# A change to a kernel

A Trainium2 kernel in Tile. Each change is traced through the code before it is run; then its result is given, and at the end why.

## The inputs

From the reference program:

~~~python
D_MODEL = 1024
BATCH = 1
SEQ = 1024
DEPTH = 2
GRID_W = 64
HEAD_DIM = 64
BLOCK = 128
A_HEADS = 8
A_KV = 2
B_HEADS = 8
B_KV = 2
WINDOW = 128
C_HEADS = 16
NA_ROWS = 8
NA_COLS = 16
MEM_LEN = 256
M_HEADS = 4
M_HEAD_DIM = 128
MEM_W = M_HEADS * M_HEAD_DIM
REL_BUCKETS = 32
REL_MAX_DIST = 128
ROPE_THETA = 10000.0
EPS = 1e-6
MIX_EVEN = A_HEADS * HEAD_DIM + B_HEADS * HEAD_DIM + MEM_W
MIX_ODD = C_HEADS * HEAD_DIM + MEM_W
SPLIT_EVEN = [A_HEADS * HEAD_DIM, A_KV * HEAD_DIM, A_KV * HEAD_DIM,
              B_HEADS * HEAD_DIM, B_KV * HEAD_DIM, B_KV * HEAD_DIM,
              MEM_W, MIX_EVEN]
SPLIT_ODD = [C_HEADS * HEAD_DIM, C_HEADS * HEAD_DIM, C_HEADS * HEAD_DIM,
             MEM_W, MIX_ODD]
IN_EVEN = sum(SPLIT_EVEN)
IN_ODD = sum(SPLIT_ODD)
N_EVEN = (DEPTH + 1) // 2
N_ODD = DEPTH // 2
kernel_name = "hybrid_grid_encoder_block"
_drawn_inputs = setup_inputs
def setup_inputs(seed: int = 0) -> dict:
    key = jax.random.key(seed)
    ks = jax.random.split(key, 16)
    f32 = jnp.float32
    nrm = lambda k, shp: jax.random.normal(k, shp, dtype=f32)
    return {
        "x": nrm(ks[0], (BATCH, SEQ, D_MODEL)),
        "mem": nrm(ks[1], (BATCH, MEM_LEN, D_MODEL)),
        "norm_gain": 1.0 + 0.05 * nrm(ks[2], (DEPTH, D_MODEL)),
        "mem_norm_gain": 1.0 + 0.05 * nrm(ks[3], (D_MODEL,)),
        "w_in_even": nrm(ks[4], (N_EVEN, D_MODEL, IN_EVEN)) * D_MODEL ** -0.5,
        "w_out_even": nrm(ks[5], (N_EVEN, MIX_EVEN, D_MODEL)) * MIX_EVEN ** -0.5,
        "q_norm_a": 1.0 + 0.05 * nrm(ks[6], (N_EVEN, HEAD_DIM)),
        "k_norm_a": 1.0 + 0.05 * nrm(ks[7], (N_EVEN, HEAD_DIM)),
        "sink_b": 0.5 * nrm(ks[8], (N_EVEN, B_HEADS)),
        "rel_bias": 0.5 * nrm(ks[9], (REL_BUCKETS, B_HEADS)),
        "w_in_odd": nrm(ks[10], (N_ODD, D_MODEL, IN_ODD)) * D_MODEL ** -0.5,
        "w_out_odd": nrm(ks[11], (N_ODD, MIX_ODD, D_MODEL)) * MIX_ODD ** -0.5,
        "rpb_c": 0.5 * nrm(ks[12], (N_ODD, C_HEADS, 2 * NA_ROWS - 1, 2 * NA_COLS - 1)),
        "w_mem_kv": nrm(ks[13], (DEPTH, D_MODEL, 2 * MEM_W)) * D_MODEL ** -0.5,
        "final_norm_gain": 1.0 + 0.05 * nrm(ks[14], (D_MODEL,)),
    }
def setup_inputs(seed=0):
    import zlib
    import numpy as np
    out = dict(_drawn_inputs(seed))
    spreads = {}
    factors = {'norm_gain': 5.645,
     'mem_norm_gain': 8.0,
     'q_norm_a': 8.0,
     'k_norm_a': 8.0,
     'sink_b': 8.0,
     'rel_bias': 3.356}
    for name, (base, spread) in spreads.items():
        noise = np.random.default_rng([zlib.crc32(name.encode()), seed]).standard_normal(out[name].shape)
        drawn = base * np.exp(spread * noise) if base else spread * noise
        out[name] = __import__('jax').numpy.asarray(drawn.astype(out[name].dtype))
    for name, factor in factors.items():
        out[name] = (out[name] * factor).astype(out[name].dtype)
    return out
~~~

## The kernel

This version passes the check below. Parts that the changes do not touch are left out, as marked.

~~~python
from contextlib import ExitStack, contextmanager
import concourse.bass as bass
import concourse.tile as tile
import numpy as np
from concourse import mybir
F32 = mybir.dt.float32
F32R = mybir.dt.float32r
I32 = mybir.dt.int32
AF = mybir.ActivationFunctionType
OP = mybir.AluOpType
AX = mybir.AxisListType
PSUM = bass.MemoryType.PSUM
DRAM = bass.MemoryType.DRAM
T = 1024
D = 1024
KT = 8
MEM = 256
EPS = 1e-6
NEG = -1e30
UNIT = 4
E_QA, E_KA, E_VA, E_QB, E_KB, E_VB, E_QM, E_G = 0, 4, 5, 6, 10, 11, 12, 16
O_Q, O_K, O_V, O_QM, O_G = 0, 8, 16, 24, 28
TC = dict(schedule_with_timeline_sim=True)
class Trunk:
    def __init__(self, tc, io):
        self.tc = tc
        self.nc = tc.nc
        self.io = io
        self.n = 0
        self.bufs = {}
        self.late = []
    def name(self, base):
        self.n += 1
        return f"{base}_{self.n}"
    def st(self, tag, shape, dtype=F32, bufs=None, pool=None):
        pool = pool or self.ph
        return pool.tile(list(shape), dtype, name=self.name(tag), tag=tag, bufs=bufs or self.bufs.get(tag, 1))
    def ps(self, tag, shape=(128, 512)):
        return self.pp.tile(list(shape), F32, name=self.name(tag), tag="p_" + tag, bufs=self.bufs["p_" + tag])
    def tiny(self, n=16):
        return self.st("st", [128, n], pool=self.base, bufs=6)
    @contextmanager
    def phase(self, name, wsplit, **bufs):
        self.bufs = bufs
        self.wsplit = wsplit
        with self.tc.tile_pool(name=name, bufs=1, reuse_waits="tile") as self.ph, \
                self.tc.tile_pool(name=name + "_ps", bufs=1, space=PSUM, reuse_waits="tile") as self.pp:
            yield
    def copy(self, out, in_, scale=1.0):
        self.nc.scalar.activation(out, in_, AF.Copy, scale=scale)
    def split(self, h, l, src):
        self.copy(h, src)
        self.nc.vector.tensor_tensor(l, src, h, op=OP.subtract)
    def flip(self, outs_ins):
        for o, i in outs_ins:
            self.nc.tensor.transpose(o, i, self.ident)
    def wunit(self, src):
        nc = self.nc
        raw = self.st("wraw", [128, UNIT * 128], pool=self.base, bufs=4)
        nc.sync.dma_start(raw, src)
        h = self.st("wh", [128, UNIT, 128], F32R, pool=self.base, bufs=4)
        l = self.st("wl", [128, UNIT, 128], F32R, pool=self.base, bufs=4)
        hf, lf = (t.rearrange("p a b -> p (a b)") for t in (h, l))
        if self.wsplit[0] == "act":
            self.copy(hf, raw)
        else:
            nc.gpsimd.tensor_scalar(hf, raw, 1.0, 1.0, op0=OP.mult, op1=OP.mult)
        (nc.gpsimd if self.wsplit[1] == "pool" else nc.vector).tensor_tensor(lf, raw, hf, op=OP.subtract)
        return h, l
    def project(self, w, nts, moving, cols, sinks, units=tuple(range(KT // UNIT))):
        nc = self.nc
        acc = [[self.ps("pj") for _ in cols] for _ in nts]
        for u in units:
            ws = [self.wunit(w[nt, :, u * UNIT * 128:(u + 1) * UNIT * 128]) for nt in nts]
            for k in range(UNIT):
                for (h, l), row in zip(ws, acc):
                    for i, (s, m) in enumerate(((h, 0), (h, 1), (l, 0))):
                        for a, (c, n) in zip(row, cols):
                            nc.tensor.matmul(a[:, :n], s[:, k, :], moving(u * UNIT + k, c, n)[m],
                                             start=(u == units[0] and k == 0 and i == 0),
                                             stop=(u == units[-1] and k == UNIT - 1 and i == 2))
        for row, sink in zip(acc, sinks):
            for a, (c, n) in zip(row, cols):
                sink(a, c, n)
    def tokens(self, w, nt, sink, natural=False):
        nc = self.nc
        def moving(kt, c, n):
            if natural:
                r = c // 64
                return tuple(t[kt].rearrange("p (b r c) -> p r b c", b=8, r=16)[:, r:r + n // 64] for t in self.h)
            return tuple(t[kt][:, c:c + n] for t in self.h)
        cols = [(0, 512), (512, 512)]
        if self.bufs["p_pj"] > 1:
            return self.project(w, [nt], moving, cols, [sink])
        ws = [self.wunit(w[nt, :, u * UNIT * 128:(u + 1) * UNIT * 128]) for u in range(KT // UNIT)]
        for c, n in cols:
            a = self.ps("pj")
            for kt in range(KT):
                h, l = ws[kt // UNIT]
                mh, ml = moving(kt, c, n)
                for i, (s, m) in enumerate(((h, mh), (h, ml), (l, mh))):
                    nc.tensor.matmul(a[:, :n], s[:, kt % UNIT, :], m, start=(kt == 0 and i == 0),
                                     stop=(kt == KT - 1 and i == 2))
            sink(a, c, n)
    def rsqrt(self, v, shape):
        nc = self.nc
        ti = self.st("rq_i", shape, I32, pool=self.base, bufs=2)
        y = self.st("rq_y", shape, pool=self.base, bufs=2)
        t = self.st("rq_t", shape, pool=self.base, bufs=2)
        nc.vector.tensor_scalar(ti, v.bitcast(I32), 1, None, op0=OP.arith_shift_right)
        nc.vector.tensor_scalar(y.bitcast(I32), ti, -1, 0x5F3759DF, op0=OP.mult, op1=OP.add)
        for _ in range(3):
            nc.vector.tensor_tensor(t, y, y, op=OP.mult)
            nc.vector.scalar_tensor_tensor(t, t, -0.5, v, op0=OP.mult, op1=OP.mult)
            nc.vector.scalar_tensor_tensor(y, t, 1.5, y, op0=OP.add, op1=OP.mult)
        return y
    def squares(self, srcs):
        for s in srcs:
            n = s.shape[-1]
            sq = self.st("sq", [128, 512])[:, :n]
            self.nc.scalar.activation(sq, s, AF.Square)
            yield sq
    def rstd_rows(self, parts, count, nb):
        nc = self.nc
        ss = self.ps("ss")
        for i, a in enumerate(parts):
            for b in range(nb):
                nc.tensor.matmul(ss[:, b:b + 1], a[:, b * 128:(b + 1) * 128], self.inv_d,
                                 start=(i == 0 and b == 0), stop=(i == count - 1), skip_group_check=True)
        v = self.st("rq_v", [128, nb], pool=self.base, bufs=2)
        nc.vector.tensor_scalar(v, ss[:, :nb], EPS, None, op0=OP.add)
        y = self.rsqrt(v, [128, nb])
        p = self.ps("tr")
        self.flip((p[:, b * 128:(b + 1) * 128], y[:, b:b + 1].to_broadcast([128, 128])) for b in range(nb))
        return p[:, :nb * 128]
    def norm_split(self, src, rows, gain, h, l):
        n = rows.shape[-1]
        hn = self.st("hn", [128, 512])
        self.nc.vector.scalar_tensor_tensor(hn[:, :n], src, self.gain[:, gain:gain + 1], rows,
                                            op0=OP.mult, op1=OP.mult)
        self.split(h, l, hn[:, :n])
    def q_pair(self, w, nt, natural=False):
        nc = self.nc
        q0, q1 = (self.st("q", [128, T], F32R) for _ in range(2))
        def sink(p, c, n):
            self.copy(q0[0:64, c:c + n], p[0:64, :n], 0.125)
            self.copy(q1[64:128, c:c + n], p[64:128, :n], 0.125)
            nc.vector.scalar_tensor_tensor(q0[64:128, c:c + n], p[0:64, :n], 0.125, q0[0:64, c:c + n],
                                           op0=OP.mult, op1=OP.subtract)
            nc.vector.scalar_tensor_tensor(q1[0:64, c:c + n], p[64:128, :n], 0.125, q1[64:128, c:c + n],
                                           op0=OP.mult, op1=OP.subtract)
        self.tokens(w, nt, sink, natural)
        return q0, q1
    def k_pair(self, w, nt, natural=False):
        nc = self.nc
        kh = [self.st("k", [128, T], F32R) for _ in range(2)]
        kl = [self.st("k", [128, T], F32R) for _ in range(2)]
        def sink(p, c, n):
            for i in range(2):
                s = slice(64 * i, 64 * i + 64)
                self.copy(kh[i][s, c:c + n], p[s, :n])
                nc.vector.tensor_tensor(kl[i][s, c:c + n], p[s, :n], kh[i][s, c:c + n], op=OP.subtract)
        self.tokens(w, nt, sink, natural)
        for i in range(2):
            s, o = slice(64 * i, 64 * i + 64), slice(64 - 64 * i, 128 - 64 * i)
            nc.sync.dma_start(kh[i][o, :].bitcast(F32), kh[i][s, :].bitcast(F32))
            nc.sync.dma_start(kl[i][o, :].bitcast(F32), kl[i][s, :].bitcast(F32))
        return [(kh[i], kl[i]) for i in range(2)]
    def pair_tokens(self, w, nts, sinks):
        nc = self.nc
        ws = [[self.wunit(w[nt, :, u * UNIT * 128:(u + 1) * UNIT * 128]) for nt in nts] for u in range(KT // UNIT)]
        for c in (0, 512):
            acc = [self.ps("pj") for _ in nts]
            for kt in range(KT):
                mh, ml = (t[kt][:, c:c + 512] for t in self.h)
                for a, (h, l) in zip(acc, ws[kt // UNIT]):
                    for i, (s, m) in enumerate(((h, mh), (h, ml), (l, mh))):
                        nc.tensor.matmul(a, s[:, kt % UNIT, :], m, start=(kt == 0 and i == 0),
                                         stop=(kt == KT - 1 and i == 2))
            for a, sink in zip(acc, sinks):
                sink(a, c, 512)
    def v_pair(self, w, nt, natural=False):
        sink, v = self.v_sink()
        self.tokens(w, nt, sink, natural)
        return v
    def v_sink(self):
        nc = self.nc
        v = self.st("v", [128, 8, 2, 128], F32R)
        def sink(p, c, n):
            vt = self.st("vt", [128, 512])
            self.copy(vt, p)
            q = self.ps("pj")
            self.flip((q[:, b * 128:(b + 1) * 128], vt[:, b * 128:(b + 1) * 128]) for b in range(4))
            o = v[:, c // 128:c // 128 + 4, :, :]
            qv = q.rearrange("p (b h d) -> p b h d", b=4, h=2)
            self.copy(o[:, :, :, 0:64], qv)
            nc.vector.tensor_tensor(o[:, :, :, 64:128], qv, o[:, :, :, 0:64], op=OP.subtract)
        return sink, v
    def gate(self, w, nt):
        nc = self.nc
        sg = self.st("sg", [128, T])
        def sink(p, c, n):
            nc.scalar.activation(sg[:, c:c + n], p[:, :n], AF.Tanh, scale=0.5)
            nc.vector.scalar_tensor_tensor(sg[:, c:c + n], sg[:, c:c + n], 1.0, p[:, :n], op0=OP.add, op1=OP.mult)
        self.tokens(w, nt, sink)
        return sg
    def gated(self, w, nt, y, dst):
        sg = self.gate(w, nt)
        self.nc.vector.tensor_tensor(y, y, sg, op=OP.mult)
        self.nc.sync.dma_start(dst, y)
    def p_parts(self, tr, n):
        nc = self.nc
        ph = self.st("ph", [128, 512], F32R)
        pl = self.st("pl", [128, 512], F32R)
        self.copy(ph[:, :n], tr[:, :n])
        nc.vector.tensor_tensor(pl[:, :n], tr[:, :n], ph[:, :n], op=OP.subtract)
        return ph[:, :n], pl[:, :n]
    def mem_kv(self, w, mem, dst):
        nc = self.nc
        def moving(kt, c, n):
            return tuple(t[:, kt, :] for t in mem)
        for h in range(4):
            kv = self.st("mkv", [128, 4, MEM], F32R)
            def ksink(p, c, n, kv=kv):
                self.split(kv[:, 0, :], kv[:, 1, :], p[:, :n])
            def vsink(p, c, n, kv=kv):
                vt = self.st("vt", [128, 512])
                self.copy(vt[:, :n], p[:, :n])
                q = self.ps("pj")
                self.flip((q[:, b * 128:(b + 1) * 128], vt[:, b * 128:(b + 1) * 128]) for b in range(2))
                self.split(kv[:, 2, :], kv[:, 3, :], q[:, :MEM])
            for nt, sink in ((h, ksink), (4 + h, vsink)):
                self.project(w, [nt], moving, [(0, MEM)], [sink])
            nc.scalar.dma_start(dst[h], kv.bitcast(F32))
    def mem_q(self, w, nt):
        qh, ql = (self.st("q", [128, T], F32R) for _ in range(2))
        def sink(p, c, n):
            self.split(qh[:, c:c + n], ql[:, c:c + n], p[:, :n])
        self.tokens(w, nt, sink)
        return qh, ql
    def mem_att(self, q, kvd):
        nc = self.nc
        scale = 128.0 ** -0.5
        qh, ql = q
        kv = self.load("mk", kvd, (128, 4, MEM))
        kh, kl = kv[:, 0, :], kv[:, 1, :]
        vh, vl = (kv[:, i, :].rearrange("p (c d) -> p c d", c=2) for i in (2, 3))
        y = self.st("yb", [128, T])
        wide = "p_sa" in self.bufs
        nb = 4 if wide else 2
        for g in range(2):
            pt = self.st("P", [128, 4, MEM])
            st = self.tiny()
            for i in range(0, 4, nb):
                s = self.ps("sa", (128, T)) if wide else self.ps("s")
                for b in range(nb):
                    q = slice((g * 4 + i + b) * 128, (g * 4 + i + b + 1) * 128)
                    o = s[:, b * MEM:(b + 1) * MEM]
                    nc.tensor.matmul(o, qh[:, q], kh, start=True, stop=False)
                    nc.tensor.matmul(o, qh[:, q], kl, start=False, stop=False)
                    nc.tensor.matmul(o, ql[:, q], kh, start=False, stop=True)
                nc.vector.tensor_reduce(st[:, i:i + nb], s.rearrange("p (b k) -> p b k", b=nb), axis=AX.X, op=OP.max)
                nc.vector.tensor_scalar(st[:, 4 + i:4 + i + nb], st[:, i:i + nb], -scale, None, op0=OP.mult)
                for b in range(nb):
                    nc.scalar.activation(pt[:, i + b, :], s[:, b * MEM:(b + 1) * MEM], AF.Exp, scale=scale,
                                         bias=st[:, 4 + i + b:5 + i + b], accum_out=st[:, 8 + i + b:9 + i + b])
                nc.vector.reciprocal(st[:, 12 + i:12 + i + nb], st[:, 8 + i:8 + i + nb])
                for b in range(nb):
                    nc.gpsimd.tensor_scalar(pt[:, i + b, :], pt[:, i + b, :], st[:, 12 + i + b:13 + i + b], 0.5,
                                            op0=OP.mult, op1=OP.mult)
            o = self.ps("pv")
            for c in range(2):
                tr = self.ps("tr")
                self.flip((tr[:, b * 128:(b + 1) * 128], pt[:, b, c * 128:(c + 1) * 128]) for b in range(4))
                ph, pl = self.p_parts(tr, 512)
                nc.tensor.matmul(o, vh[:, c, :], ph, start=(c == 0), stop=False)
                nc.tensor.matmul(o, vh[:, c, :], pl, start=False, stop=False)
                nc.tensor.matmul(o, vl[:, c, :], ph, start=False, stop=(c == 1))
            self.copy(y[:, g * 512:(g + 1) * 512], o)
        return y
    def band_rows(self):
        nc = self.nc
        rb = self.st("rb", [32, 8])
        nc.scalar.dma_start(rb, self.io["rel_bias"])
        oh = self.st("rt1", [128, 512])[:32]
        nc.scalar.dma_start(oh, self.io["c_onehot"])
        mk = self.st("rt2", [128, 512])[:8]
        nc.scalar.dma_start(mk, self.io["c_band"])
        p = self.ps("tr")
        nc.tensor.matmul(p[:8, :], rb, oh, start=True, stop=True)
        ext = self.st("rqn", [128, 512])[:8]
        nc.vector.tensor_tensor(ext, p[:8, :], mk, op=OP.add)
        z = self.dr.tile([8, 128, 512], F32, name="band_rows")
        nc.scalar.dma_start(z, ext[:, None, :].to_broadcast([8, 128, 512]))
        return z
    def window_pair(self, qs, ks, v, kv, band, h0, sink, y):
        nc = self.nc
        kh, kl = ks
        bias = self.st("bias", [128, 2, 384])
        for i in range(2):
            b = band[h0 + i]
            src = bass.AP(tensor=b.tensor, offset=b.offset + 255 - 128, ap=[[511, 128], [1, 384]])
            nc.sync.dma_start(bias[:, i, :], src)
        for g in range(4):
            st = self.tiny(24)
            nm, sm, es, r, d = (st[:, 4 * j:4 * j + 4] for j in range(1, 6))
            pts = []
            o = self.ps("pv")
            ov = o.rearrange("p (h b q) -> p h b q", h=2, b=2)
            spans = []
            for b in range(2):
# ... lines 312 to 315 left out
                spans.append((lo, hi, n))
                s = self.ps("sa", (128, 2, 512))
                pt = self.st("P", [128, 2, 384])
                for i in range(2):
                    q = qs[i][:, blk * 128:(blk + 1) * 128]
                    nc.tensor.matmul(s[:, i, :n], q, kh[:, lo * 128:hi * 128], start=True, stop=False)
                    nc.tensor.matmul(s[:, i, :n], q, kl[:, lo * 128:hi * 128], start=False, stop=True)
                    nc.vector.tensor_tensor_reduce(pt[:, i, :n], s[:, i, :n], bias[:, i, bo:bo + n], op0=OP.add,
                                                   op1=OP.max, scale=1.0, scalar=sink[:, h0 + i:h0 + i + 1],
                                                   accum_out=st[:, 2 * b + i:2 * b + i + 1])
                pts.append(pt)
            nc.vector.tensor_scalar(nm, st[:, 0:4], -1.0, None, op0=OP.mult)
            nc.vector.tensor_tensor(d.rearrange("p (b i) -> p b i", b=2), nm.rearrange("p (b i) -> p b i", b=2),
                                    sink[:, None, h0:h0 + 2].to_broadcast([128, 2, 2]), op=OP.add)
# ... lines 330 to 338 left out
            for b in range(2):
                n = spans[b][2]
                for i in range(2):
                    j = 2 * b + i
                    nc.gpsimd.tensor_scalar(pts[b][:, i, :n], pts[b][:, i, :n], r[:, j:j + 1], 0.5,
                                            op0=OP.mult, op1=OP.mult)
            todo = [(b, c) for b in range(2) for c in range(spans[b][0], spans[b][1])]
            for t in range(0, len(todo), 2):
# ... lines 347 to 359 left out
            for i in range(2):
# ... lines 361 to 363 left out
                nc.vector.tensor_tensor(dst, a, b, op=OP.add)
    def rope_tables(self):
        nc, io = self.nc, self.io
        self.tabs = {}
        for k in "kq":
            g = self.st("g2", [128, 2, 64])
            nc.scalar.dma_start(g, io[f"g_{k}"].to_broadcast([128, 2, 64]))
            self.tabs[k] = []
            for nm, j in (("c_cos", 0), ("c_sin", 1)):
                t = self.st(nm + k, [128, 8, 64])
                nc.scalar.dma_start(t, io[nm])
                nc.vector.scalar_tensor_tensor(t, t, 0.125 if k == "q" else 1.0,
                                               g[:, j:j + 1, :].to_broadcast([128, 8, 64]), op0=OP.mult, op1=OP.mult)
                self.tabs[k].append(t)
    def rope_sink(self, tables, dup, dsts):
        nc = self.nc
        cg, sg = tables
        def sink(p, c, n):
            hf = c // 512
            raw = self.st("raw", [128, 512])
            self.copy(raw, p)
            tk = self.ps("tr")
            self.flip((tk[:, b * 128:(b + 1) * 128], raw[:, b * 128:(b + 1) * 128]) for b in range(4))
            t1 = self.st("rt1", [128, 512])
            ss = self.st("rss", [128, 8])
            nc.scalar.activation(t1, tk, AF.Square)
            nc.vector.tensor_reduce(ss, t1.rearrange("p (a d) -> p a d", d=64), axis=AX.X, op=OP.add)
            nc.vector.tensor_scalar(ss, ss, 1.0 / 64, EPS, op0=OP.mult, op1=OP.add)
            y = self.rsqrt(ss, [128, 8])
            qn = self.st("rqn", [128, 512])
            nc.vector.tensor_tensor(qn.rearrange("p (a d) -> p a d", d=64), tk.rearrange("p (a d) -> p a d", d=64),
                                    y[:, :, None].to_broadcast([128, 8, 64]), op=OP.mult)
            bs = slice(hf * 4, hf * 4 + 4)
            u = self.st("rt2", [128, 512])
            q4, t4, u4 = (x.rearrange("p (b h d) -> p b h d", b=4, h=2) for x in (qn, t1, u))
            nc.gpsimd.tensor_tensor(t4, q4, cg[:, bs, None, :].to_broadcast([128, 4, 2, 64]), op=OP.mult)
            for a in range(4):
                o, i = a * 16, (a ^ 1) * 16
                nc.vector.tensor_tensor(u4[:, :, :, o:o + 16], q4[:, :, :, i:i + 16],
                                        sg[:, bs, None, o:o + 16].to_broadcast([128, 4, 2, 16]), op=OP.mult)
            nc.vector.tensor_tensor(t1, t1, u, op=OP.add)
            parts = [self.st("rp", [128, 4, 2, 2, 64], F32R) for _ in range(2 if dup else 1)]
            if dup:
                ph, pl = parts
                self.copy(ph[:, :, :, 0, :], t4)
                self.copy(ph[:, :, :, 1, :], t4)
                for e in range(2):
                    nc.vector.tensor_tensor(pl[:, :, :, e, :], t4, ph[:, :, :, e, :], op=OP.subtract)
            else:
                ph = parts[0]
                self.copy(ph[:, :, :, 0, :], t4)
                nc.vector.tensor_tensor(ph[:, :, :, 1, :], t4, ph[:, :, :, 0, :], op=OP.subtract)
            def back():
                for j, part in enumerate(parts):
                    for h in range(2):
                        b4 = self.ps("tr")
                        self.flip((b4[:, b * 128:(b + 1) * 128],
                                   part.bitcast(F32)[:, b, h].rearrange("p a d -> p (a d)")) for b in range(4))
                        o = self.st("so", [128, 512], F32R)
                        self.copy(o, b4)
                        nc.sync.dma_start(dsts[h * len(parts) + j][:, c:c + n], o.bitcast(F32))
            self.late.append(back)
            if len(self.late) > 1:
                self.late.pop(0)()
        return sink
    def load(self, tag, src, shape=(128, T)):
        t = self.st(tag, shape, F32R)
        self.nc.sync.dma_start(t.bitcast(F32), src)
        return t
    def global_head(self, q, ks, v, kv, y, p0):
        nc = self.nc
        kh, kl = ks
# ... lines 436 to 464 left out
    def offset_table(self):
        nc = self.nc
        rpb = self.io["rpb_c"]
        t = self.dr.tile([16, 3, 8, 31, 8], F32, name="offsets")
        z = self.st("rt2", [128, 512])[:, :248]
        nc.vector.memset(z, 0.0)
        flat = t.rearrange("h k c d e -> (h k c d e)").rearrange("(p a n) -> p a n", p=128, a=3)
        nc.scalar.dma_start(flat, z[:, None, :].to_broadcast([128, 3, 248]))
        for kb in range(3):
            for c in range(8):
                o = 8 * (kb - 1) - c + 15
                nc.scalar.dma_start(t[:, kb, c, 8:23, :], rpb[:, :, o:o + 8])
        return t
    def near_bias(self, table, h0):
        nc = self.nc
        u = self.st("u", [128, 2, 3, 128])
        for r in range(16):
            src = table[h0:h0 + 2, :, :, 15 - r:31 - r, :].rearrange("h k c d e -> c h k (d e)")
            nc.sync.dma_start(u[r * 8:r * 8 + 8], src)
        bm = self.st("bm", [128, 2, 5, 128])
        for i in range(2):
            nc.gpsimd.tensor_tensor(bm[:, i, 1:4, :], u[:, i], self.cmask[:, 1:4, :], op=OP.add)
            nc.gpsimd.tensor_tensor(bm[:, i, 0, :], u[:, i, 0], self.cmask[:, 0, :], op=OP.add)
            nc.gpsimd.tensor_tensor(bm[:, i, 4, :], u[:, i, 2], self.cmask[:, 4, :], op=OP.add)
        return bm
    def near_head(self, q, ks, v, i, bm, y):
# ... lines 491 to 493 left out
        pts = {}
        acc = [self.ps("pv") for _ in range(2)]
        def values(j):
            b0, b1 = max(0, j - 1), min(8, j + 2)
            tr = self.ps("tr")
            self.flip((tr[:, (b - b0) * 128:(b - b0 + 1) * 128], pts[b][:, (j - b + 1) * 128:(j - b + 2) * 128])
                      for b in range(b0, b1))
            parts = self.p_parts(tr, (b1 - b0) * 128)
            for part in parts:
                for a in range(2):
                    lo, hi = max(b0, 4 * a), min(b1, 4 * a + 4)
                    if lo < hi:
                        nc.tensor.matmul(acc[a][:, (lo - 4 * a) * 128:(hi - 4 * a) * 128], v[:, j, i, :],
                                         part[:, (lo - b0) * 128:(hi - b0) * 128],
                                         start=(part is parts[0] and j == (0, 3)[a]),
                                         stop=(part is parts[1] and j == (4, 7)[a]), skip_group_check=True)
        def close(a):
            bt = self.st("bt", [64, 512])
            self.copy(bt, acc[a][64:128, :])
            nc.vector.tensor_tensor(y[p0:p0 + 64, a * 512:(a + 1) * 512], acc[a][0:64, :], bt, op=OP.add)
        for b in range(8):
            lo, hi = max(0, b - 1), min(8, b + 2)
            n = (hi - lo) * 128
            s = self.ps("s")
            qb = q[:, b * 128:(b + 1) * 128]
            nc.tensor.matmul(s[:, :n], qb, kh[:, lo * 128:hi * 128], start=True, stop=False)
            nc.tensor.matmul(s[:, :n], qb, kl[:, lo * 128:hi * 128], start=False, stop=True)
            pt = self.st("pn", [128, 384])
            st = self.tiny()
# ... lines 523 to 525 left out
            nc.vector.tensor_tensor_reduce(o.rearrange("p (k e) -> p k e", e=128),
                                           s[:, :n].rearrange("p (k e) -> p k e", e=128), bias,
                                           op0=OP.add, op1=OP.max, scale=1.0, scalar=NEG, accum_out=st[:, 0:1])
            nc.vector.tensor_scalar(st[:, 1:2], st[:, 0:1], -1.0, None, op0=OP.mult)
            nc.scalar.activation(o, o, AF.Exp, bias=st[:, 1:2], accum_out=st[:, 2:3])
            nc.vector.reciprocal(st[:, 3:4], st[:, 2:3])
            nc.gpsimd.tensor_scalar(o, o, st[:, 3:4], 0.5, op0=OP.mult, op1=OP.mult)
            pts[b] = pt
            if b:
# ... lines 535 to 538 left out
        close(1)
    def out_project(self, w, ysrc, order, res, done):
        nc = self.nc
        for hf in range(2):
            c0 = hf * 512
            parts = {}
            for u in order:
                for k in range(u * UNIT, (u + 1) * UNIT):
                    yr = self.st("yr", [128, 512])
                    nc.sync.dma_start(yr, ysrc[k][:, c0:c0 + 512])
                    h, l = (self.st("yq", [128, 512], F32R) for _ in range(2))
                    self.split(h, l, yr)
                    parts[k] = (h, l)
            xs = []
            acc = []
            def sink(p, c, n):
                nt = len(xs)
                r = self.st("res", [128, 512])
                nc.sync.dma_start(r, res[nt][:, c0:c0 + 512])
                x = self.st("x", [128, 512])
                nc.vector.tensor_tensor(x, p, r, op=OP.add)
                sq = self.st("sq" if nt else "acc", [128, 512])
                nc.scalar.activation(sq, x, AF.Square)
                if 0 < nt < 7:
                    nc.gpsimd.tensor_tensor(acc[0], acc[0], sq, op=OP.add)
                else:
                    acc.append(sq)
                xs.append(x)
            for nt in range(0, 8, 2):
                self.project(w, [nt, nt + 1], lambda kt, c, n: parts[kt], [(0, 512)], [sink, sink], units=order)
            done(hf, xs, acc)
    def build(self):
        nc, tc, io = self.nc, self.tc, self.io
        with ExitStack() as ctx:
            E = ctx.enter_context
            self.dr = E(tc.tile_pool(name="dr", bufs=1, space=DRAM))
            self.base = E(tc.tile_pool(name="base", bufs=1))
            self.hp = E(tc.tile_pool(name="hp", bufs=1))
            def new_h():
                self.h = [[self.st("H", [128, T], F32R, pool=self.hp, bufs=16) for _ in range(KT)] for _ in range(2)]
            self.ident = self.st("ident", [128, 128], pool=self.base)
            nc.scalar.dma_start(self.ident, io["c_ident"])
            self.gain = self.st("gain", [128, 32], pool=self.base)
            nc.scalar.dma_start(self.gain, io["gains"])
            self.inv_d = self.st("inv_d", [128, 1], pool=self.base)
            nc.vector.memset(self.inv_d, 1.0 / D)
            def dram(n, name, shape=(128, T)):
                return [self.dr.tile(list(shape), F32, name=f"{name}{k}") for k in range(n)]
            yd = [dram(12, f"y{l}_") for l in range(2)]
            memd = dram(2, "memn", (128, KT, MEM))
            kvd = [dram(4, f"kv{l}_", (128, 4, MEM)) for l in range(2)]
            x1d = dram(8, "x1_")
            qd, kd = dram(8, "qa"), dram(4, "ka")
            vd = dram(1, "va", (128, 8, 2, 128))[0]
            we, wo = io["w_e"], io["w_o"]
            with self.phase("prep", ("act", "pool"), p_pj=3, p_tr=3, p_ss=2, vt=2, raw=2, rp=2, so=3, mkv=2, sq=2, hn=2,
                            rt1=2, rt2=2, rqn=2, rss=2):
                mem = [self.st("mem", [128, KT, MEM], F32R, bufs=2) for _ in range(2)]
                outer = self.ph
                with tc.tile_pool(name="start", bufs=1, reuse_waits="tile") as self.ph:
                    xs = [[self.st("x", [128, 512], bufs=16) for _ in range(KT)] for _ in range(2)]
                    for hf in range(2):
                        for kt in range(KT):
                            nc.sync.dma_start(xs[hf][kt], io["xT"][kt, :, hf * 512:(hf + 1) * 512])
                    ms = self.st("m", [128, KT, MEM])
                    nc.scalar.dma_start(ms, io["memT"])
                    new_h()
                    for hf in range(2):
                        c = slice(hf * 512, (hf + 1) * 512)
                        rows = self.rstd_rows(self.squares(xs[hf]), KT, 4)
                        for kt in range(KT):
                            self.norm_split(xs[hf][kt], rows, kt, self.h[0][kt][:, c], self.h[1][kt][:, c])
                    rows = self.rstd_rows(self.squares(ms[:, kt, :] for kt in range(KT)), KT, 2)
                    for kt in range(KT):
                        self.norm_split(ms[:, kt, :], rows, 16 + kt, mem[0][:, kt, :], mem[1][:, kt, :])
                    for d, t in zip(memd, mem):
                        nc.scalar.dma_start(d, t.bitcast(F32))
                with tc.tile_pool(name="rope", bufs=1, reuse_waits="tile") as self.ph:
                    self.rope_tables()
                    vs, v = self.v_sink()
                    self.pair_tokens(we, [E_KA, E_VA], [self.rope_sink(self.tabs["k"], True, kd), vs])
                    nc.sync.dma_start(vd, v.bitcast(F32))
                    for j in range(4):
                        self.tokens(we, E_QA + j, self.rope_sink(self.tabs["q"], False, qd[2 * j:2 * j + 2]))
                        if j == 0:
                            self.mem_kv(io["w_mem0"], mem, kvd[0])
                    while self.late:
                        self.late.pop(0)()
                    band = self.band_rows()
                    offs = self.offset_table()
                self.ph = outer
            with self.phase("l0", ("pool", "dve"), q=4, k=4, mk=1, v=2, P=5, ph=3, pl=3, sg=1, yb=3, bt=2, vt=1, bias=2,
                            p_sa=2, p_tr=2, p_pv=1, p_pj=1):
                self.even(we, qd, kd, vd, kvd[0], band, yd[0])
            with self.phase("out0", ("pool", "dve"), yq=28, yr=3, res=2, x=10, acc=2, hn=2, mkv=1, vt=1, p_ss=1, p_pj=4, p_tr=2):
                def done(hf, xs, acc):
                    if hf == 0:
                        new_h()
                    for kt in range(KT):
                        nc.sync.dma_start(x1d[kt][:, hf * 512:(hf + 1) * 512], xs[kt])
                    rows = self.rstd_rows(acc, 2, 4)
                    for kt in range(KT):
                        c = slice(hf * 512, (hf + 1) * 512)
                        self.norm_split(xs[kt], rows, 8 + kt, self.h[0][kt][:, c], self.h[1][kt][:, c])
                self.out_project(io["w_oe"], yd[0], (2, 0, 1), io["xT"], done)
                mem = [self.load("mem%d" % i, memd[i], (128, KT, MEM)) for i in range(2)]
                self.mem_kv(io["w_mem1"], mem, kvd[1])
            with self.phase("l1", ("pool", "dve"), q=4, k=5, mk=1, v=2, P=2, pn=6, ph=3, pl=3, sg=1, yb=2, bt=2, vt=2,
                            p_s=2, p_tr=2, p_pv=2, p_pj=2):
                self.odd(wo, kvd[1], offs, yd[1])
            with self.phase("out1", ("pool", "dve"), yq=34, yr=4, res=2, x=14, acc=2, sq=1, p_ss=1, p_pj=4, p_tr=2):
                def done(hf, xs, acc):
                    rows = self.rstd_rows(acc, 2, 4)
                    for kt in range(KT):
                        nc.vector.scalar_tensor_tensor(xs[kt], xs[kt], self.gain[:, 24 + kt:25 + kt], rows,
                                                       op0=OP.mult, op1=OP.mult)
                        nc.sync.dma_start(io["out"][kt, :, hf * 512:(hf + 1) * 512], xs[kt])
                self.out_project(io["w_oo"], yd[1], (2, 0, 1), x1d, done)
    def even(self, w, qd, kd, vd, kvd, band, yd):
        nc = self.nc
        sink = self.st("sink", [128, 8])
        nc.sync.dma_start(sink, self.io["sink_b"].to_broadcast([128, 8]))
        va = self.load("v", vd, (128, 8, 2, 128))
        mq = self.mem_q(w, E_QM)
        for j in range(4):
            kv = j // 2
            if j % 2 == 0:
                ka = [self.load("k", kd[kv * 2 + i]) for i in range(2)]
            y = self.st("yb", [128, T])
            for i in range(2):
                q = self.load("q", qd[2 * j + i])
                self.global_head(q, ka, va, kv, y, 64 * i)
            self.gated(w, E_G + j, y, yd[j])
            if j == 3:
                kb = self.k_pair(w, E_KB, True)
                vb = self.v_pair(w, E_VB, True)
                qb = self.q_pair(w, E_QB, True)
            y = self.mem_att(mq, kvd[j])
            if j < 3:
                mq = self.mem_q(w, E_QM + j + 1)
            self.gated(w, E_G + 8 + j, y, yd[8 + j])
        for j in range(4):
            y = self.st("yb", [128, T])
            self.window_pair(qb, kb[j // 2], vb, j // 2, band, 2 * j, sink, y)
            if j < 3:
                qb = self.q_pair(w, E_QB + j + 1, True)
            self.gated(w, E_G + 4 + j, y, yd[4 + j])
    def odd(self, w, kvd, offs, yd):
        nc = self.nc
        self.cmask = self.st("cmask", [128, 5, 128])
        nc.sync.dma_start(self.cmask, self.io["c_near"])
        def qkv(j):
            return self.near_bias(offs, 2 * j), self.k_pair(w, O_K + j), self.v_pair(w, O_V + j), self.q_pair(w, O_Q + j)
        mq = self.mem_q(w, O_QM)
        for h in range(4):
            y = self.mem_att(mq, kvd[h])
            if h < 3:
                mq = self.mem_q(w, O_QM + h + 1)
            else:
                now = qkv(0)
            self.gated(w, O_G + 8 + h, y, yd[8 + h])
        for j in range(8):
            bm, ks, v, q = now
            y = self.st("yb", [128, T])
            for i in range(2):
                self.near_head(q[i], ks[i], v, i, bm, y)
            self.gated(w, O_G + j, y, yd[j])
            if j < 7:
                now = qkv(j + 1)
def _perm():
    t = np.arange(T).reshape(16, 8, 8)
    return t.transpose(1, 0, 2).reshape(-1)
def _constants():
# ... lines 712 to 738 left out
    m = np.zeros((128, 5, 128), bool)
    for i, (b, k) in enumerate(((7, 6), (3, 2), (3, 3), (3, 4), (0, 1))):
        cq, ck = 8 * b + cc, 8 * k + cc
        cs = np.clip(cq - 8, 0, 48)
# ... lines 743 to 745 left out
def _tiles(w):
    k, n = w.shape
    return np.ascontiguousarray(w.reshape(k // 128, 128, n // 128, 128).transpose(2, 1, 0, 3)).reshape(n // 128, 128, -1)
def layout(i):
# ... lines 750 to 762 left out
    d["w_mem0"] = _tiles(a["w_mem_kv"][0])
    d["w_mem1"] = _tiles(a["w_mem_kv"][1])
# ... lines 765 to 771 left out
def kernel(**inputs):
# ... lines 773 to 776 left out
    io = {k: nc.dram_tensor(k, v.shape, mybir.dt.from_np(v.dtype), kind="ExternalInput").ap() for k, v in arrays.items()}
    io["out"] = nc.dram_tensor("out", (8, 128, T), F32, kind="ExternalOutput").ap()
# ... lines 779 to 786 left out
~~~

## The check

Each version is built for the chip and then run in the instruction-level simulator with its race detector on. The run must end, and the outputs must be finite and agree with the reference within bounds. A version can fail by a data race, a semaphore race, a deadlock, NaN or inf, wrong values, a read of memory that it has not written, or a refusal by the build. The simulator fills memory that was never written with NaN and refuses most reads of bytes that still belong to an earlier tile. Tile gives a tile its slot at its first write; tiles of one tag take their slots in the order in which the code first writes them, while other ready work may be reordered; a deadlock over slots is found when the kernel is built.

## Change 1, to the kernel above

~~~diff
--- before.py
+++ after.py
@@ -40,10 +40,10 @@
     def tiny(self, n=16):
         return self.st("st", [128, n], pool=self.base, bufs=6)
     @contextmanager
-    def phase(self, name, wsplit, **bufs):
+    def phase(self, name, wsplit, side="left", **bufs):
         self.bufs = bufs
         self.wsplit = wsplit
-        with self.tc.tile_pool(name=name, bufs=1, reuse_waits="tile") as self.ph, \
+        with self.tc.tile_pool(name=name, bufs=1, reuse_waits="tile", side=side) as self.ph, \
                 self.tc.tile_pool(name=name + "_ps", bufs=1, space=PSUM, reuse_waits="tile") as self.pp:
             yield
     def copy(self, out, in_, scale=1.0):
@@ -166,19 +166,19 @@
             nc.sync.dma_start(kh[i][o, :].bitcast(F32), kh[i][s, :].bitcast(F32))
             nc.sync.dma_start(kl[i][o, :].bitcast(F32), kl[i][s, :].bitcast(F32))
         return [(kh[i], kl[i]) for i in range(2)]
-    def pair_tokens(self, w, nts, sinks):
-        nc = self.nc
-        ws = [[self.wunit(w[nt, :, u * UNIT * 128:(u + 1) * UNIT * 128]) for nt in nts] for u in range(KT // UNIT)]
-        for c in (0, 512):
-            acc = [self.ps("pj") for _ in nts]
-            for kt in range(KT):
-                mh, ml = (t[kt][:, c:c + 512] for t in self.h)
-                for a, (h, l) in zip(acc, ws[kt // UNIT]):
-                    for i, (s, m) in enumerate(((h, mh), (h, ml), (l, mh))):
-                        nc.tensor.matmul(a, s[:, kt % UNIT, :], m, start=(kt == 0 and i == 0),
-                                         stop=(kt == KT - 1 and i == 2))
-            for a, sink in zip(acc, sinks):
-                sink(a, c, 512)
+    def pair_weights(self, w, nts):
+        return [[self.wunit(w[nt, :, u * UNIT * 128:(u + 1) * UNIT * 128]) for nt in nts] for u in range(KT // UNIT)]
+    def pair_tokens(self, ws, c, sinks):
+        nc = self.nc
+        acc = [self.ps("pj") for _ in sinks]
+        for kt in range(KT):
+            mh, ml = (t[kt][:, c:c + 512] for t in self.h)
+            for a, (h, l) in zip(acc, ws[kt // UNIT]):
+                for i, (s, m) in enumerate(((h, mh), (h, ml), (l, mh))):
+                    nc.tensor.matmul(a, s[:, kt % UNIT, :], m, start=(kt == 0 and i == 0),
+                                     stop=(kt == KT - 1 and i == 2))
+        for a, sink in zip(acc, sinks):
+            sink(a, c, 512)
     def v_pair(self, w, nt, natural=False):
         sink, v = self.v_sink()
         self.tokens(w, nt, sink, natural)
@@ -215,11 +215,11 @@
         self.copy(ph[:, :n], tr[:, :n])
         nc.vector.tensor_tensor(pl[:, :n], tr[:, :n], ph[:, :n], op=OP.subtract)
         return ph[:, :n], pl[:, :n]
-    def mem_kv(self, w, mem, dst):
+    def mem_kv(self, w, mem, dst, *heads):
         nc = self.nc
         def moving(kt, c, n):
             return tuple(t[:, kt, :] for t in mem)
-        for h in range(4):
+        for h in heads:
             kv = self.st("mkv", [128, 4, MEM], F32R)
             def ksink(p, c, n, kv=kv):
                 self.split(kv[:, 0, :], kv[:, 1, :], p[:, :n])
@@ -231,7 +231,7 @@
                 self.split(kv[:, 2, :], kv[:, 3, :], q[:, :MEM])
             for nt, sink in ((h, ksink), (4 + h, vsink)):
                 self.project(w, [nt], moving, [(0, MEM)], [sink])
-            nc.scalar.dma_start(dst[h], kv.bitcast(F32))
+            nc.sync.dma_start(dst[h], kv.bitcast(F32))
     def mem_q(self, w, nt):
         qh, ql = (self.st("q", [128, T], F32R) for _ in range(2))
         def sink(p, c, n):
@@ -591,42 +591,47 @@
             qd, kd = dram(8, "qa"), dram(4, "ka")
             vd = dram(1, "va", (128, 8, 2, 128))[0]
             we, wo = io["w_e"], io["w_o"]
-            with self.phase("prep", ("act", "pool"), p_pj=3, p_tr=3, p_ss=2, vt=2, raw=2, rp=2, so=3, mkv=2, sq=2, hn=2,
-                            rt1=2, rt2=2, rqn=2, rss=2):
+            with self.phase("prep", ("act", "pool"), "right", p_pj=3, p_tr=3, p_ss=2, vt=2, raw=3, rp=3, so=4, mkv=2,
+                            sq=2, hn=3, rt1=3, rt2=2, rqn=2, rss=3, v=1):
                 mem = [self.st("mem", [128, KT, MEM], F32R, bufs=2) for _ in range(2)]
                 outer = self.ph
-                with tc.tile_pool(name="start", bufs=1, reuse_waits="tile") as self.ph:
-                    xs = [[self.st("x", [128, 512], bufs=16) for _ in range(KT)] for _ in range(2)]
-                    for hf in range(2):
+                with tc.tile_pool(name="start", bufs=1, reuse_waits="tile") as start:
+                    xs = [[self.st("x", [128, 512], pool=start, bufs=16) for _ in range(KT)] for _ in range(2)]
+                    ms = self.st("m", [128, KT, MEM], pool=start)
+                    new_h()
+                    def load_half(hf):
                         for kt in range(KT):
                             nc.sync.dma_start(xs[hf][kt], io["xT"][kt, :, hf * 512:(hf + 1) * 512])
-                    ms = self.st("m", [128, KT, MEM])
-                    nc.scalar.dma_start(ms, io["memT"])
-                    new_h()
-                    for hf in range(2):
+                    def norm_half(hf):
                         c = slice(hf * 512, (hf + 1) * 512)
                         rows = self.rstd_rows(self.squares(xs[hf]), KT, 4)
                         for kt in range(KT):
                             self.norm_split(xs[hf][kt], rows, kt, self.h[0][kt][:, c], self.h[1][kt][:, c])
+                    load_half(0)
+                    norm_half(0)
+                    ws = self.pair_weights(we, [E_KA, E_VA])
+                    load_half(1)
+                    self.rope_tables()
+                    nc.sync.dma_start(ms, io["memT"])
+                    vs, v = self.v_sink()
+                    sinks = [self.rope_sink(self.tabs["k"], True, kd), vs]
+                    self.pair_tokens(ws, 0, sinks)
+                    norm_half(1)
+                    self.pair_tokens(ws, 512, sinks)
+                    nc.sync.dma_start(vd, v.bitcast(F32))
                     rows = self.rstd_rows(self.squares(ms[:, kt, :] for kt in range(KT)), KT, 2)
                     for kt in range(KT):
                         self.norm_split(ms[:, kt, :], rows, 16 + kt, mem[0][:, kt, :], mem[1][:, kt, :])
                     for d, t in zip(memd, mem):
-                        nc.scalar.dma_start(d, t.bitcast(F32))
-                with tc.tile_pool(name="rope", bufs=1, reuse_waits="tile") as self.ph:
-                    self.rope_tables()
-                    vs, v = self.v_sink()
-                    self.pair_tokens(we, [E_KA, E_VA], [self.rope_sink(self.tabs["k"], True, kd), vs])
-                    nc.sync.dma_start(vd, v.bitcast(F32))
-                    for j in range(4):
-                        self.tokens(we, E_QA + j, self.rope_sink(self.tabs["q"], False, qd[2 * j:2 * j + 2]))
-                        if j == 0:
-                            self.mem_kv(io["w_mem0"], mem, kvd[0])
-                    while self.late:
-                        self.late.pop(0)()
-                    band = self.band_rows()
-                    offs = self.offset_table()
-                self.ph = outer
+                        nc.sync.dma_start(d, t.bitcast(F32))
+                for j in range(4):
+                    self.tokens(we, E_QA + j, self.rope_sink(self.tabs["q"], False, qd[2 * j:2 * j + 2]))
+                    if j == 0:
+                        band = self.band_rows()
+                        offs = self.offset_table()
+                    self.mem_kv(io["w_mem0"], mem, kvd[0], j)
+                while self.late:
+                    self.late.pop(0)()
             with self.phase("l0", ("pool", "dve"), q=4, k=4, mk=1, v=2, P=5, ph=3, pl=3, sg=1, yb=3, bt=2, vt=1, bias=2,
                             p_sa=2, p_tr=2, p_pv=1, p_pj=1):
                 self.even(we, qd, kd, vd, kvd[0], band, yd[0])
@@ -642,7 +647,7 @@
                         self.norm_split(xs[kt], rows, 8 + kt, self.h[0][kt][:, c], self.h[1][kt][:, c])
                 self.out_project(io["w_oe"], yd[0], (2, 0, 1), io["xT"], done)
                 mem = [self.load("mem%d" % i, memd[i], (128, KT, MEM)) for i in range(2)]
-                self.mem_kv(io["w_mem1"], mem, kvd[1])
+                self.mem_kv(io["w_mem1"], mem, kvd[1], 0, 1, 2, 3)
             with self.phase("l1", ("pool", "dve"), q=4, k=5, mk=1, v=2, P=2, pn=6, ph=3, pl=3, sg=1, yb=2, bt=2, vt=2,
                             p_s=2, p_tr=2, p_pv=2, p_pj=2):
                 self.odd(wo, kvd[1], offs, yd[1])
~~~

### Trace

1. The diff, in order.
 - `phase` gains `side`, which goes to the SBUF pool only.
 - `pair_tokens` is split into `pair_weights` and a per-half `pair_tokens(ws, c, sinks)`. Tags wraw, wh, wl and p_pj.
 - `mem_kv` takes `*heads`, and its store moves from `nc.scalar` to `nc.sync`.
 - The prep phase gets side "right" and new counts: raw=3, rp=3, so=4, hn=3, rt1=3, rss=3, v=1.
 - Pool "start" is now bound to `start`, so only x and m live in it. The "rope" pool is gone.
 - Loads, norms, rope tables and the K/V projection are interleaved inside "start". Q projections and `mem_kv` heads follow it.
 - The out0 call passes heads 0, 1, 2, 3.

2. Weights. `pair_weights` makes KT // UNIT = 2 units for 2 nts, so 4 wraw, 4 wh and 4 wl, each with bufs=4. Between it and `pair_tokens(ws, 512, sinks)` come `load_half(1)`, `rope_tables`, `v_sink`, the first half and `norm_half(1)`. None of these calls `wunit`. The next `wunit` is in `tokens(we, E_QA)`, after the last matmul on `ws`. No slot cycle here.

3. Is h written before each use? `pair_tokens(ws, 0, sinks)` reads `t[kt][:, 0:512]`, which `norm_half(0)` writes. `pair_tokens(ws, 512, sinks)` reads columns 512:1024, written by `norm_half(1)` just before. `self.h` is set by `new_h()` ahead of both. Each xs half is loaded before its norm. ms is loaded before its `squares`. `tokens` for Q comes after both halves. All reads have writers.

4. PSUM. p_pj=3, p_tr=3 and p_ss=2 make 8 banks of 2 KiB, the whole of PSUM, as before. In `pair_tokens` two accumulators are live. The V sink takes a third p_pj for its transpose while p is still only read by `self.copy(vt, p)`. Three slots suffice. In `mem_kv` one accumulator and one q are live. `norm_half(1)` holds one p_tr until its 8 `scalar_tensor_tensor` reads end, and nothing in those reads needs another p_tr. Closed.

5. rp with 3 slots. Does the late `back` form a cycle? K half 0 writes two parts (slots 0, 1) and appends `back`. K half 1 writes ph into slot 2, and pl needs slot 0. Slot 0 is released by the transposes of the first `back`, which is traced after pl. Those transposes read data already complete. Their p_tr tiles follow only tk in tag order, and tk of half 1 is freed by the Square and the qn multiply. The `so` copy and its DMA need nothing of pl. Ready work may go ahead of the waiting pl subtract, so this resolves. With 2 slots the waiting part would have been ph itself, so the new count is looser. The Q sinks write one part each: a middle trip holds the previous part and the new one.

6. `mem_kv` per head. Head j reads `w_mem0[j]` and `w_mem0[4 + j]` and writes `kvd[0][j]` for j = 0..3. All four are written before `even` loads `kvd[j]`. mkv=2, and each kv is released by its store. In out0 the four heads are named explicitly. The move to `nc.sync` changes only the queue, and the dependency on the DRAM tile is still tracked. `memd` stores have the split writes of `mem` before them.

7. band and offs. `band_rows` uses rb, rt1, rt2, rqn and one p_tr, and `offset_table` uses rt2. `self.late` may hold a `back` whose part is in rp. It holds no rt tile, because `back` reads only `parts`. Both DRAM tables are written before l0 and l1 read them. Closed.

8. Does the SBUF fit, now that prep absorbs what "rope" held while "start" is open? Bytes per partition:
 - base: wraw, wh, wl = 3 × 4 × 2048 = 24576; ident 512; gain 128; st 6 × 96 = 576; rq tags 4 × 2 × 32 = 256; inv_d 4. Sum 26052.
 - hp: 16 × 4096 = 65536.
 - start: x 16 × 2048 = 32768; m 8 × 256 × 4 = 8192. Sum 40960.
 - prep: mem 2 × 8192 = 16384; vt 4096; raw 6144; rp 3 × 4096 = 12288; so 8192; mkv 2 × 4096 = 8192; sq 4096; hn 6144; rt1 6144; rt2 4096; rqn 4096; v 8192; g2 512; four tables 4 × 2048 = 8192; rss 96; rb 32. Sum 96896.
 Together 26052 + 65536 + 40960 + 96896 = 229444 bytes, about 224.1 KiB before any padding. The Trainium skill's SBUF page gives 224 KiB active and about 208 KiB usable (212992 bytes) after the DMA scratch. The total is 16452 bytes above the usable figure.

9. Could the sum avoid being simultaneous? "start" is nested inside the prep phase, so both pools are open together, and `side` moves prep to the other end without shrinking it. Suppose tags first used after "start" closes, mkv 8192 and rb 32, were counted only later. The rest is 221220 bytes, still 8228 above 212992. The tags raw, rp, so, rt1, rt2, rqn, vt, v and the tables are all written by the K/V projection inside "start".

10. Is the accounting consistent with the old code? The old start stage was 16384 (mem) + 40960 + sq 4096 + hn 4096 = 65536 above base and hp. The old rope stage held about 58.5 KiB plus mem. These two never coexisted, so both fit with room. out0 sums to yq 56 + yr 6 + res 4 + x 20 + acc 4 + sq 2 + hn 4 + mem0 and mem1 16 + mkv 4 + vt 2 = 118 KiB, plus 91588 bytes of base and hp: 212420 bytes, just under 212992. The same arithmetic therefore admits the largest fully printed phase and rejects the new prep.

11. The `side` keyword of `tile_pool` is not used elsewhere in the printed code, and the Trainium skill does not say how pools are placed. Left-out lines (`_constants`, `layout`, `kernel`, `global_head`, `window_pair`, `near_head`) do not enter the prep sum.

12. Weighing. Data flow, weight slots, PSUM banks, rp rotation and DRAM tables close. The space total does not: prep and "start", open together over base and hp, ask for about 224 KiB against 208 KiB. This would be met at pool allocation, before any simulation. The remaining doubt is whether the builder places by narrower lifetimes than whole pools. The forecast is a refusal by the build for lack of SBUF space.

Verdict before the run: the build refuses it (chance of passing: 15 in 100).

### Result

The version was refused by the build.

~~~text
ValueError: Not enough space for pool "start" with 40 kb per partition, max_allocated=0 in MemoryType.SB. There was 23.75 kb per partition left
  Pool allocated at kernel.py:598
  line 785, in kernel: Trunk(tc, io).build()
  line 572, in build: with ExitStack() as ctx:
~~~

## Trying a fix

Step 8 holds: "start" asks 40 kb, its x and m, but base, hp and prep leave 23.75 kb, 16.25 kb short. Eight x slots return 16 kb, since `norm_half(0)` precedes `load_half(1)`; `hn=2` returns 2 kb. Fewer than eight x slots would deadlock a half.

~~~diff
--- before.py
+++ after.py
@@ -593,9 +593,9 @@
             we, wo = io["w_e"], io["w_o"]
             with self.phase("prep", ("act", "pool"), "right", p_pj=3, p_tr=3, p_ss=2, vt=2, raw=3, rp=3, so=4, mkv=2,
-                            sq=2, hn=3, rt1=3, rt2=2, rqn=2, rss=3, v=1):
+                            sq=2, hn=2, rt1=3, rt2=2, rqn=2, rss=3, v=1):
                 mem = [self.st("mem", [128, KT, MEM], F32R, bufs=2) for _ in range(2)]
                 outer = self.ph
                 with tc.tile_pool(name="start", bufs=1, reuse_waits="tile") as start:
-                    xs = [[self.st("x", [128, 512], pool=start, bufs=16) for _ in range(KT)] for _ in range(2)]
+                    xs = [[self.st("x", [128, 512], pool=start, bufs=8) for _ in range(KT)] for _ in range(2)]
                     ms = self.st("m", [128, KT, MEM], pool=start)
                     new_h()
~~~

"start" falls to 16 + 8 = 24 kb and the space left rises to 25.75 kb, so it fits with 1.75 kb over. Each second-half load now waits for the square and the `norm_split` of a first-half tile, both traced earlier, so no slot cycle arises. Two hn slots served the old norms. The remaining risks are the release of the right-hand pool before l0 and a fault that the refusal hid, perhaps in the rp rotation. Chance of passing: 85 in 100.

The patched version passed the check.

The pass confirms that 24 kb for "start" fits and that the x slot reuse closes in the build and the simulator; the patched version was not run on a chip. It cures the shortage, since fewer slots are reserved. It gives up the third `hn` slot and the overlap in which second-half loads could land before the first half's norm has finished with its x tiles. No run tested either edit alone.

## Why change 1 failed

The deciding rule is the skill's SBUF figure of about 208 KiB usable per partition, which all pools open at one time share.

What protected these lines before was `as self.ph`. It sent the norm tiles to "start" and the K/V tiles to "rope", two pools opened one after the other. The change binds "start" to `start` and leaves `self.ph` on "prep", so the rope tiles stand beside x and m.

On a chip. The build refuses this version, so no program exists and nothing reaches a chip.

The trace in hindsight. Step 8 decided it: its total of 229444 bytes recounts except that `rq_v` is [128, 4], 16 bytes a slot and not 32, which makes the unpadded sum 32 bytes smaller. Its excess of 16452 bytes lies within 188 bytes of the shortage that the message gives.

Step 5 has one false clause: "Their p_tr tiles follow only tk in tag order". Between the two tk tiles `norm_half(1)` also takes a p_tr, through `rstd_rows`. It is freed by the norm's reads, so the closure holds, and the patched version's pass agrees. Step 9 says that the K/V projection writes the tables; `rope_tables` writes them, also inside "start", so its point stands.

The refusal settles step 9 and the lifetime doubt of step 12: the space left matches prep with mkv and rb included, though both are first used after "start" closes. Step 10's 212420 bytes for out0 recounts but for the same 32 bytes of `rq_v`, so it still stays under 212992. No verdict rested on left-out lines.

To carry over. When a change merges pools that were opened in turn into one that stays open around another, add up in bytes every tag of all pools open together, including tags first used later, and compare with about 208 KiB per partition.
